# A change to a kernel

A Trainium2 kernel in Tile. Each change is traced through the code before it is run; then its result is given, and at the end why.

## The inputs

From the reference program:

~~~python
D_MODEL = 1024
BATCH = 1
SEQ = 1024
DEPTH = 2
GRID_W = 64
CTX_LEN = 256
MIX_WIDTH = D_MODEL
F_GROUPS = 4
F_CH = MIX_WIDTH // 2 // F_GROUPS
F_WIDTH = F_GROUPS * F_CH
H_DIFF = 4
DH = MIX_WIDTH // 2 // H_DIFF // 2
DV = 2 * DH
QK_WIDTH = H_DIFF * 2 * DH
ATT_WIDTH = H_DIFF * DV
F0 = 0
Q0 = F0 + F_WIDTH
K0 = Q0 + QK_WIDTH
V0 = K0 + QK_WIDTH
G0 = V0 + ATT_WIDTH
EVEN_IN = G0 + MIX_WIDTH
CONV_WIDTH = MIX_WIDTH
CONV_K = 3
ODD_IN = 4 * CONV_WIDTH
N_EVEN = (DEPTH + 1) // 2
N_ODD = DEPTH // 2
ROPE_BASE = 10000.0
Q_BLOCK = 128
EPS = 1e-6
ATTN_SCALE = DH ** -0.5
DEPTH_2 = 1
D_RG = D_MODEL
RG_BLOCK_W = 256
RG_BLOCKS = D_RG // RG_BLOCK_W
CONV_W = 4
RG_C = 8.0
HG_EXPAND = 128
HG_HEADS = D_MODEL // HG_EXPAND
HG_DK = HG_EXPAND
HG_DV = D_MODEL // HG_HEADS
HG_CHUNK = 32
F_MIN = 1e-30
D_FF = 4 * D_MODEL
NORM_EPS = 1e-6
SPLIT_SIZES = (D_RG, D_RG, HG_HEADS * HG_DK, HG_HEADS * HG_DK, HG_HEADS * HG_DV, HG_HEADS * HG_DV, D_MODEL, D_MODEL)
def setup_inputs(seed=0):
    out = dict(first_inputs(seed))
    for name, value in second_inputs(seed + 1).items():
        if name != "x":
            out[name + "_2"] = value
    return out
def setup_inputs(seed=0):
    import zlib
    import numpy as np
    out = dict(_drawn_inputs(seed))
    spreads = {}
    factors = {'even_q_norm': 8.0,
     'even_k_norm': 8.0,
     'even_lambda_q1': 8.0,
     'even_lambda_q2': 3.228,
     'even_subln': 6.681,
     'norm_mix_2': 7.257,
     'b_r_2': 45.131,
     'b_i_2': 35.306,
     'hg_norm_2': 24.88,
     'norm_mlp_2': 18.59,
     'norm_final_2': 7.419,
     'conv_b_2': 6.322}
    for name, (base, spread) in spreads.items():
        noise = np.random.default_rng([zlib.crc32(name.encode()), seed]).standard_normal(out[name].shape)
        drawn = base * np.exp(spread * noise) if base else spread * noise
        out[name] = __import__('jax').numpy.asarray(drawn.astype(out[name].dtype))
    for name, factor in factors.items():
        out[name] = (out[name] * factor).astype(out[name].dtype)
    return out
~~~

## The kernel

This version passes the check below. Parts that the changes do not touch are left out, as marked.

~~~python
import math
from contextlib import ExitStack
import numpy as np
import concourse.bass as bass
import concourse.tile as tile
from concourse import mybir
from concourse._compat import with_exitstack
F32 = mybir.dt.float32
F32R = mybir.dt.float32r
U32 = mybir.dt.uint32
AF = mybir.ActivationFunctionType
ALU = mybir.AluOpType
AX = mybir.AxisListType
PSUM = bass.MemoryType.PSUM
DRAM = bass.MemoryType.DRAM
P = 128
N = 1024
HN = 512
NCTX = 256
NK = N + NCTX
KT = 8
EPS = 1e-6
F_MIN = 1e-30
LAM_INIT = 0.8 - 0.6 * math.exp(0.0)
_COLS = {}
_ncol = 0
for _n, _w in (
    ("norm_g", 16), ("ada_b", 48), ("odd_conv_w", 24), ("norm_mix", 8), ("conv_w", 32),
    ("conv_b", 8), ("b_r", 8), ("b_i", 8), ("lam", 8), ("lb", 8), ("norm_mlp", 8),
    ("norm_final", 8), ("hg_norm", 1), ("subln", 1), ("q_norm", 1), ("k_norm", 1),
):
# ... lines 32 to 38 stand in the diff
    dbg = dbg or {}
    V, A, G, TE, SY = nc.vector, nc.scalar, nc.gpsimd, nc.tensor, nc.sync
    def dump(name, ap):
        if name in dbg:
            SY.dma_start(out=dbg[name], in_=ap)
    const = ctx.enter_context(tc.tile_pool(name="const", bufs=1))
    dr = ctx.enter_context(tc.tile_pool(name="dr", bufs=1, space=DRAM))
    cols = const.tile([P, NCOL], F32, name="cols")
    SY.dma_start(out=cols, in_=t["cols"])
    def col(name, i=0, n=1):
        o = _COLS[name][0]
        return cols[:, o + i : o + i + n]
    ident = const.tile([P, P], F32, name="ident")
    SY.dma_start(out=ident, in_=t["ident"])
    ones = const.tile([P, P], F32, name="ones")
    G.memset(ones, 1.0)
    bones = const.tile([P, P], F32, name="bones")
    G.memset(bones, 0.0)
    G.memset(bones[0:64, 0:64], 1.0)
    G.memset(bones[64:128, 64:128], 1.0)
    epsc = const.tile([P, 1], F32, name="epsc")
    G.memset(epsc, EPS)
    onec = const.tile([P, 1], F32, name="onec")
# ... lines 62 to 71 stand in the diff
    fo_d = dr.tile([4, P, N], F32, name="fo_d")
    y_d = dr.tile([7, P, N], F32, name="y_d")
# ... lines 74 to 86 stand in the diff
        for i, (ah, al, bh, bl) in enumerate(pairs):
            TE.matmul(ps, ah, bh, start=(first and i == 0), stop=False)
            TE.matmul(ps, ah, bl, start=False, stop=False)
            TE.matmul(ps, al, bh, start=False, stop=(last and i == n - 1))
    def wx(w, X, half, k):
        wh, wl = w
        xh, xl = X[half]
        return wh[:, k * P : (k + 1) * P], wl[:, k * P : (k + 1) * P], xh[:, k, :], xl[:, k, :]
    def gemm(psp, w, X, half, tag="g"):
        ps = psp.tile([P, HN], F32, tag=tag, name="ps_" + tag)
        mm3(ps, [wx(w, X, half, k) for k in range(KT)])
        return ps
    def newton_rstd(ss, n, wk, w=HN, bufs=2):
        r0 = wk.tile([P, w], F32, tag="nr%d" % w, bufs=bufs, name="nr_r")
        A.activation(r0, ss, AF.Abs_reciprocal_sqrt, bias=epsc, scale=1.0 / n)
        v = wk.tile([P, w], F32, tag="nr%d" % w, bufs=bufs, name="nr_v")
        V.tensor_scalar(out=v, in0=ss, scalar1=1.0 / n, scalar2=EPS, op0=ALU.mult, op1=ALU.add)
        r = wk.tile([P, w], F32, tag="rr%d" % w, bufs=2, name="nr_o")
        A.activation(r, r0, AF.Square)
        V.tensor_tensor(out=r, in0=r, in1=v, op=ALU.mult)
        V.scalar_tensor_tensor(out=r, in0=r, scalar=-3.0, in1=r0, op0=ALU.add, op1=ALU.mult)
        return r
# ... lines 109 to 120 stand in the diff
    class Stats:
        def __init__(self, wk):
            self.wk, self.n, self.sqs = wk, 0, []
            self.acc = wk.tile([P, HN], F32, tag="acc", name="acc", bufs=2)
        def add(self, x):
            self.n += 1
            if self.n == 1:
                A.activation(self.acc, x, AF.Square)
                return
            sq = self.wk.tile([P, HN], F32, tag="sq", name="sq", bufs=2)
            A.activation(sq, x, AF.Square)
            if self.n < KT:
                G.tensor_tensor(out=self.acc, in0=self.acc, in1=sq, op=ALU.add)
            else:
                self.last = sq
        def rstd(self, psp, tag="g"):
# ... lines 137 to 141 left out
    def residual_gemm(wsrc, X, xprev, gate, xnew, psp, wk, store, after):
        st = [Stats(wk) for _ in range(2)]
        for grp in GROUPS:
            ws = [load_w(wsrc[m]) for m in grp]
            for half in range(2):
                cs = slice(half * HN, (half + 1) * HN)
# ... lines 148 to 159 left out
                if grp[-1] == KT - 1:
                    with tc.high_priority(offset=120):
                        after(half, st[half])
    adac = const.tile([P, 48], F32, name="adac")
    adax = const.tile([P, 16], F32, name="adax")
    s0 = const.tile([P, 8], F32, name="s0")
    s0c = const.tile([P, 8], F32, name="s0c")
    s1 = const.tile([P, 8], F32, name="s1")
    s2 = const.tile([P, 8], F32, name="s2")
    s3 = const.tile([P, 8], F32, name="s3")
    s4 = const.tile([P, 8], F32, name="s4")
    for s_, nm in ((s2, "norm_mix"), (s3, "norm_mlp"), (s4, "norm_final")):
        V.tensor_scalar(out=s_, in0=col(nm, 0, 8), scalar1=-0.5, scalar2=None, op0=ALU.mult)
    lamneg = const.tile([P, 1], F32, name="lamneg")
    qs = const.tile([P, 8, 4, 2], F32, name="qs")
    def scale_cols(dst, sc, g):
        V.tensor_scalar(out=dst, in0=sc, scalar1=-0.5, scalar2=-0.5, op0=ALU.mult, op1=ALU.add)
        V.tensor_tensor(out=dst, in0=dst, in1=g, op=ALU.mult)
# ... lines 178 to 246 stand in the diff
            lj = wk.tile([P, 64], F32, tag="lj", name="lj", bufs=1)
            for j in range(2):
                V.scalar_tensor_tensor(out=lj, in0=lq[:, 2 * j, :], scalar=1.0, in1=lq[:, 2 * j + 1, :],
                                       op0=ALU.mult, op1=ALU.mult, accum_out=lsum[:, j : j + 1])
            lexp = wk.tile([P, 2], F32, tag="lexp", name="lexp", bufs=1)
            A.activation(lexp, lsum, AF.Exp)
            V.tensor_tensor(out=lamneg, in0=lexp[:, 1:2], in1=lexp[:, 0:1], op=ALU.subtract)
            V.tensor_scalar(out=lamneg, in0=lamneg, scalar1=-LAM_INIT, scalar2=None, op0=ALU.add)
        dump("hh0", h[0][0].bitcast(F32))
        hcp = sa.enter_context(tc.tile_pool(name="hcp", bufs=1))
        hch = hcp.tile([P, KT, NCTX], F32R, name="hch")
        hcl = hcp.tile([P, KT, NCTX], F32R, name="hcl")
        with ExitStack() as sc_:
            wk = sc_.enter_context(tc.tile_pool(name="wkc0", bufs=2))
            V.tensor_tensor(out=adax, in0=adax, in1=col("ada_b", 0, 16), op=ALU.add)
            scale_cols(s0c, adax[:, 8:16], col("norm_g", 0, 8))
            xc = wk.tile([P, KT, NCTX], F32, tag="xc", name="xc", bufs=1)
            SY.dma_start(out=xc, in_=t["ctxT"].rearrange("k p n -> p k n"))
            ps = psp.tile([P, HN], F32, tag="g6", name="ps_nc")
            for k in range(KT):
                sq = wk.tile([P, HN], F32, tag="sq", name="sqc", bufs=3)
                A.activation(sq[:, :NCTX], xc[:, k, :], AF.Square)
                TE.matmul(ps[:, :NCTX], ones, sq[:, :NCTX], start=(k == 0), stop=(k == KT - 1))
            r = newton_rstd(ps[:, :NCTX], float(N), wk, NCTX)
            for k in range(KT):
                norm_tile(xc[:, k, :], r, s0c[:, k : k + 1], adax[:, k : k + 1], hch[:, k, :], hcl[:, k, :], wk)
        with ExitStack() as skq:
            wk = skq.enter_context(tc.tile_pool(name="wkk", bufs=2))
            ropec = wk.tile([P, N], F32, tag="ropec", name="ropec", bufs=1)
            ropes = wk.tile([P, N], F32, tag="ropes", name="ropes", bufs=1)
            SY.dma_start(out=ropec, in_=t["ropec"])
            SY.dma_start(out=ropes, in_=t["ropes"])
            def t2(name, dt=F32):
                return wk.tile([P, HN], dt, tag="t2", name=name, bufs=10)
            def gps(i):
                return "g%d" % (i % 4 + 2)
            def rope(ps, g, cs, dst):
                kg = t2("kg")
# ... lines 285 to 293 stand in the diff
                for half in range(2):
                    cs = slice(half * HN, (half + 1) * HN)
                    ps = gemm(psp, w, h, half, tag=gps(2 * hd + half))
                    sq = t2("qsq")
                    A.activation(sq, ps, AF.Square)
                    for b in range(4):
                        TE.matmul(psq[:, half * 4 + b, hd, :], sq[:, b * P : (b + 1) * P], bones[:, 0:128:64], start=True, stop=True)
                    qq = t2("qq")
# ... lines 302 to 309 stand in the diff
            for hd in range(4):
                w = load_w(wsrc[8 + hd])
                for o, n, half in ((0, HN, 0), (HN, HN, 1), (N, NCTX, None)):
                    if half is None:
                        ps = psp.tile([P, HN], F32, tag=gps(ip), name="ps_kc")
                        mm3(ps[:, :n], [(w[0][:, k * P : (k + 1) * P], w[1][:, k * P : (k + 1) * P], hch[:, k, :], hcl[:, k, :]) for k in range(KT)])
                    else:
                        ps = gemm(psp, w, h, half, tag=gps(ip))
                    ip += 1
                    sq = t2("ksq")
                    A.activation(sq[:, :n], ps[:, :n], AF.Square)
                    pn = psp.tile([P, HN], F32, tag="g%d" % (ip % 2), name="ps_kn")
                    TE.matmul(pn[:, :n], bones, sq[:, :n], start=True, stop=True)
                    r = newton_rstd(pn[:, :n], 64.0, wk, n)
                    kk = t2("kk")
                    if half is None:
                        A.activation(kk[:, :n], ps[:, :n], AF.Copy, scale=col("k_norm"))
                    else:
                        rope(ps, col("k_norm"), slice(half * HN, (half + 1) * HN), kk)
# ... lines 329 to 336 stand in the diff
            dftl = wf.tile([P, 4, 2, 256], F32R, name="dftl", bufs=1)
            for i in range(4):
                ds_ = wf.tile([P, HN], F32, tag="ds", name="ds_", bufs=1)
                SY.dma_start(out=ds_, in_=t["dft"][i])
                split(ds_, dfth[:, i].rearrange("p a b -> p (a b)"), dftl[:, i].rearrange("p a b -> p (a b)"))
            dc = wf.tile([P, 256], F32, tag="dc", name="dc", bufs=1)
            SY.dma_start(out=dc, in_=t["dchan"])
            alt = wf.tile([P, HN], F32, tag="alt", name="alt", bufs=1)
            SY.dma_start(out=alt, in_=t["alt"].broadcast_to([P, HN]))
            for g in range(4):
                u = U[g]
                ue = wf.tile([P, HN + 1], F32, tag="ue", name="ue", bufs=1)
                uo = wf.tile([P, HN], F32, tag="uo", name="uo", bufs=1)
                V.tensor_tensor(out=ue[:, 1:HN], in0=u[:, 1:HN], in1=u[:, N - 1 : HN : -1], op=ALU.add)
                A.activation(ue[:, 0 : HN + 1 : HN], u[:, 0 : HN + 1 : HN], AF.Copy)
                V.tensor_tensor(out=uo[:, 1:HN], in0=u[:, 1:HN], in1=u[:, N - 1 : HN : -1], op=ALU.subtract)
# ... lines 353 to 360 left out
                jk = wf.tile([P, HN], F32, tag="pp", name="jk2", bufs=1)
# ... lines 362 to 375 left out
                fo = wf.tile([P, N], F32, tag="fo", name="fo", bufs=1)
# ... lines 377 to 394 left out
            for n2 in range(2):
                ws = [load_w(t["w_ev"][2 * n2 + i]) for i in range(2)]
                for tt in range(10):
                    ps = psp.tile([P, HN], F32, tag="g%d" % (tt % 6), name="ps_v")
                    prs = []
                    for k in range(KT):
                        if tt >= 8:
                            lh, ll = hch[:, k, (tt - 8) * P : (tt - 7) * P], hcl[:, k, (tt - 8) * P : (tt - 7) * P]
                        else:
                            hf, o = divmod(tt * P, HN)
                            lh, ll = h[hf][0][:, k, o : o + P], h[hf][1][:, k, o : o + P]
                        c0 = (k % 4) * 256
                        prs.append((lh, ll, ws[k // 4][0][:, c0 : c0 + 256], ws[k // 4][1][:, c0 : c0 + 256]))
                    mm3(ps[:, :256], prs)
                    vh = wf.tile([P, 256], F32R, tag="t1", name="vh", bufs=4)
                    vl = wf.tile([P, 256], F32R, tag="t1", name="vl", bufs=4)
# ... lines 411 to 542 stand in the diff
    ph = ctx.enter_context(ExitStack())
    wn = ph.enter_context(tc.tile_pool(name="wn", bufs=2))
    e2b = ph.enter_context(tc.tile_pool(name="e2b", bufs=2))
    def e2at(name, dt=F32):
        return e2a.tile([P, KT, HN], dt, tag="e", name=name)
    def e2bt(name, dt=F32):
        return e2b.tile([P, KT, HN], dt, tag="e", name=name)
    def hpair(alloc, name):
        return alloc(name + "h", F32R), alloc(name + "l", F32R)
    x1 = [e2at("x1_%d" % i) for i in range(2)]
    h1 = []
    def after(half, st):
        r = st.rstd(psp, "c")
        hp = hpair(e2bt if half == 0 else e1t, "h1_%d" % half)
        for k in range(KT):
            norm_tile(x1[half][:, k, :], r, s1[:, k : k + 1], adac[:, 24 + k : 25 + k], hp[0][:, k, :], hp[1][:, k, :], wn)
# ... lines 559 to 562 left out
    with ExitStack() as sd:
        wd = sd.enter_context(tc.tile_pool(name="wkd", bufs=1))
        for ct in range(KT):
            wb = [load_w(t["w_oi"][s * 8 + ct]) for s in (1, 2)]
# ... lines 567 to 575 left out
            wb = [load_w(t["w_oi"][s * 8 + ct]) for s in (3, 0)]
            for half in range(2):
                pg = gemm(psp, wb[0], h1, half)
                pb = gemm(psp, wb[1], h1, half)
                sg = wk.tile([P, HN], F32, tag="t2", name="sgo", bufs=4)
# ... lines 581 to 603 left out
    with ExitStack() as sr:
# ... lines 605 to 611 left out
        A.activation(la, la, AF.Exp, scale=-1.0)
        V.tensor_scalar(out=lw, in0=la, scalar1=2.0, scalar2=None, op0=ALU.add)
        V.reciprocal(out=lw, in_=lw)
        V.tensor_tensor(out=lw, in0=la, in1=lw, op=ALU.mult)
        V.tensor_tensor(out=lz, in0=lw, in1=lw, op=ALU.mult)
# ... lines 617 to 620 left out
        V.scalar_tensor_tensor(out=lp, in0=lp, scalar=2.0, in1=lw, op0=ALU.mult, op1=ALU.mult)
        V.tensor_scalar(out=sp, in0=col("lam", 0, 8), scalar1=-1.0, scalar2=0.0, op0=ALU.mult, op1=ALU.max)
        V.tensor_tensor(out=sp, in0=sp, in1=lp, op=ALU.add)
        V.tensor_scalar(out=sp, in0=sp, scalar1=4.0, scalar2=None, op0=ALU.mult)
        for b in range(4):
# ... lines 626 to 650 left out
            for j in range(2):
                ct = 2 * b + j
                gts = []
                for gi, nm in ((0, "b_r"), (1, "b_i")):
                    gt = wr.tile([P, N], F32, tag="gt", name="gt", bufs=4)
                    for half in range(2):
                        cs = slice(half * HN, (half + 1) * HN)
                        ps = psp.tile([P, HN], F32, tag="c", name="ps_gt")
                        prs = []
                        for k in range(2):
                            c0 = ((gi * 2 + j) * 2 + k) * P
# ... lines 662 to 680 left out
                for half in range(2):
                    cs = slice(half * HN, (half + 1) * HN)
# ... lines 683 to 691 left out
    wh_ = hp_.enter_context(tc.tile_pool(name="wkh", bufs=1))
# ... lines 693 to 696 left out
    V.tensor_tensor(out=sm1, in0=col("lb", 0, 8), in1=col("lb", 0, 8), op=ALU.subtract)
    A.activation(sm1, sm1, AF.Exp)
    V.reciprocal(out=oml, in_=sm1)
    V.tensor_tensor(out=sm1, in0=sm1, in1=oml, op=ALU.mult)
    V.tensor_tensor(out=lb, in0=sm1, in1=sm1, op=ALU.subtract)
    V.tensor_scalar(out=lb, in0=lb, scalar1=0.0, scalar2=1.0, op0=ALU.max, op1=ALU.min)
    V.tensor_scalar(out=oml, in0=lb, scalar1=-1.0, scalar2=1.0, op0=ALU.mult, op1=ALU.add)
    V.tensor_scalar(out=hgc, in0=col("hg_norm"), scalar1=-0.5, scalar2=None, op0=ALU.mult)
    msk = wh_.tile([P, 5, 256], F32, name="msk")
    SY.dma_start(out=msk, in_=t["masks"])
# ... lines 707 to 710 left out
    for hd in range(8):
# ... lines 712 to 715 left out
        for half in range(2):
            cs = slice(half * HN, (half + 1) * HN)
# ... lines 718 to 724 left out
        for half in range(2):
            cs = slice(half * HN, (half + 1) * HN)
            ps = gemm(psp, w, h2, half)
            A.activation(qq[:, cs], ps, AF.Silu)
        if hd % 2 == 0:
            ws = [load_w(t["w_hv"][hd + i]) for i in range(2)]
# ... lines 731 to 738 left out
        vh = vt[:, :, (hd % 2) * P : (hd % 2) * P + P]
# ... lines 740 to 742 left out
        fe, fo = fv[:, :, 0], fv[:, :, 1]
        rf = wh_.tile([P, HN], F32, tag="rf", name="rf", bufs=1)
        V.reciprocal(out=rf, in_=fo)
        V.tensor_tensor(out=qv[:, :, 1], in0=qv[:, :, 1], in1=fo, op=ALU.mult)
        V.tensor_tensor(out=kv[:, :, 1], in0=kv[:, :, 1], in1=rf, op=ALU.mult)
        def diag_scores():
            ps = psp.tile([P, HN], F32, tag="c", name="ps_lv")
            pv = ps[:, :256].rearrange("p (c u) -> p c u", c=8)
# ... lines 751 to 757 left out
        ps = diag_scores()
        V.tensor_tensor(out=p32, in0=ps, in1=msk[:, 0, :], op=ALU.mult)
        T = wh_.tile([P, HN], F32, tag="T", name="T2", bufs=2)
        G.tensor_tensor(out=T, in0=fe, in1=fo, op=ALU.mult)
        V.tensor_tensor(out=qv, in0=qv, in1=fe.unsqueeze(2).broadcast_to([P, HN, 2]), op=ALU.mult)
        V.tensor_tensor(out=kv, in0=kv, in1=fo.unsqueeze(2).broadcast_to([P, HN, 2]), op=ALU.mult)
        Pm = Pb[0]
        b = 2
        for lev in range(6):
# ... lines 767 to 769 left out
            elif b == 32:
                ps = psp.tile([P, HN], F32, tag="c", name="ps_32")
                pv = ps[:, :256].rearrange("p (c u) -> p c u", c=8)
                for c in range(8):
                    for g in (0, 2):
                        s_ = c * P + g * 32
# ... lines 776 to 782 left out
            else:
                ps = psp.tile([P, HN], F32, tag="c", name="ps_64")
                pv = ps.rearrange("p (c u) -> p c u", c=8)
# ... lines 786 to 789 left out
            nb = N // (2 * b)
# ... lines 791 to 800 left out
        for c0 in (0, 4):
            cn = min(4, 7 - c0)
            pt = psp.tile([P, 4, P], F32, tag="c", name="ps_ke")
# ... lines 804 to 807 left out
        for c0 in (0, 4):
# ... lines 809 to 821 left out
        for half in range(2):
            po = psp.tile([P, 4, P], F32, tag="c", name="ps_ho")
# ... lines 824 to 829 left out
            if "o2" in dbg:
                od = wk.tile([P, HN], F32, tag="t2", name="od", bufs=4)
                V.tensor_copy(od, pof)
                SY.dma_start(out=dbg["o2"][hd][:, half * HN : (half + 1) * HN], in_=od)
            sq = wh_.tile([P, HN], F32, tag="sq", name="hsq", bufs=2)
            A.activation(sq, pof, AF.Square)
            pn = psp.tile([P, HN], F32, tag="c", name="ps_hn")
# ... lines 837 to 850 left out
    wn = ctx.enter_context(tc.tile_pool(name="wn2", bufs=2))
# ... lines 852 to 854 left out
    for half in range(2):
# ... lines 856 to 868 left out
        st = [Stats(wn) for _ in range(2)]
# ... lines 870 to 927 left out
    ], axis=1)
# ... lines 929 to 946 left out
    half = 32
    freqs = (f(10000.0) ** (-np.arange(0, half, 2, dtype=f) / f(half))).astype(f)
    pr = np.repeat(np.arange(N // 64, dtype=f), 64)
    pc = np.tile(np.arange(64, dtype=f), N // 64)
    rc, rs = np.zeros((P, N), f), np.zeros((P, N), f)
# ... lines 952 to 955 left out
        rs[p] = np.sin(ang) * (-1.0 if d % 32 < 16 else 1.0)
# ... lines 957 to 963 left out
    sc = 1.0 / math.sqrt(N * P)
# ... lines 965 to 967 left out
    ms = [((si // 2 == ti // 2) & (si <= ti)).astype(f)]
# ... lines 969 to 989 left out
~~~

## The check

Each version is built for the chip and then run in the instruction-level simulator with its race detector on. The run must end, and the outputs must be finite and agree with the reference within bounds. A version can fail by a data race, a semaphore race, a deadlock, NaN or inf, wrong values, a read of memory that it has not written, or a refusal by the build. The simulator fills memory that was never written with NaN and refuses most reads of bytes that still belong to an earlier tile. Tile gives a tile its slot at its first write; tiles of one tag take their slots in the order in which the code first writes them, while other ready work may be reordered; a deadlock over slots is found when the kernel is built.

## Change 1, to the kernel above

~~~diff
--- before.py
+++ after.py
@@ -32,7 +32,7 @@
     _COLS[_n] = (_ncol, _w)
     _ncol += _w
 NCOL = _ncol
-AOFF = (450, 450, 300, 150)
+CFG = dict(manual=0, gfirst=2)
 @with_exitstack
 def hybrid_stack(ctx: ExitStack, tc: tile.TileContext, t, out, dbg=None):
     nc = tc.nc
@@ -62,10 +62,8 @@
     G.memset(onec, 1.0)
     x1_d = dr.tile([KT, P, N], F32, name="x1_d")
     x2_d = dr.tile([KT, P, N], F32, name="x2_d")
-    kh_d = dr.tile([4, P, NK], F32, name="kh_d")
-    kl_d = dr.tile([4, P, NK], F32, name="kl_d")
-    qh_d = dr.tile([4, P, N], F32, name="qh_d")
-    ql_d = dr.tile([4, P, N], F32, name="ql_d")
+    k_d = dr.tile([4, 2, P, NK], F32, name="k_d")
+    q_d = dr.tile([4, 2, 2, P, 2, HN], F32, name="q_d")
     vh_d = dr.tile([10, P, 512], F32, name="vh_d")
     vl_d = dr.tile([10, P, 512], F32, name="vl_d")
     sg_d = dr.tile([4, P, N], F32, name="sg_d")
@@ -74,13 +72,17 @@
     class W:
         pool = None
         nb = (2, 3, 3)
-    def load_w(ap, lo=None):
-        ws = W.pool.tile([P, 1024], F32, tag="ws", name="ws", bufs=W.nb[0])
-        SY.dma_start(out=ws, in_=ap)
-        wh = W.pool.tile([P, 1024], F32R, tag="wh", name="wh", bufs=W.nb[1])
-        A.activation(wh, ws, AF.Copy)
-        wl = W.pool.tile([P, 1024], F32R, tag="wl", name="wl", bufs=W.nb[2])
-        (lo or V).tensor_tensor(out=wl, in0=ws, in1=wh.bitcast(F32), op=ALU.subtract)
+    def load_w(ap, parts=1, pool=None, nb=None):
+        pool, nb = pool or W.pool, nb or W.nb
+        ws = pool.tile([P, 1024], F32, tag="ws", name="ws", bufs=nb[0])
+        wh = pool.tile([P, 1024], F32R, tag="wh", name="wh", bufs=nb[1])
+        wl = pool.tile([P, 1024], F32R, tag="wl", name="wl", bufs=nb[2])
+        n = 1024 // parts
+        for i in range(parts):
+            c_ = slice(i * n, (i + 1) * n)
+            SY.dma_start(out=ws[:, c_], in_=ap[:, c_])
+            A.activation(wh[:, c_], ws[:, c_], AF.Copy)
+            V.tensor_tensor(out=wl[:, c_], in0=ws[:, c_], in1=wh[:, c_].bitcast(F32), op=ALU.subtract)
         return wh, wl
     def mm3(ps, pairs, first=True, last=True):
         n = len(pairs)
@@ -109,12 +111,16 @@
     def split(src, hi, lo):
         A.activation(hi, src, AF.Copy)
         V.tensor_tensor(out=lo, in0=src, in1=hi.bitcast(F32), op=ALU.subtract)
-    def norm_tile(x, r, s, sh, hh, hl, wk):
-        tt = wk.tile([P, x.shape[1]], F32, tag="nt", name="nt", bufs=2)
+    def norm_tile(x, r, s, sh, hh, hl, wk, pool=False):
+        w_ = x.shape[1]
+        tt = wk.tile([P, w_], F32, tag="nt%d" % w_, name="nt", bufs=2)
         V.scalar_tensor_tensor(out=tt, in0=x, scalar=s, in1=r, op0=ALU.mult, op1=ALU.mult)
+        if pool and sh is not None:
+            A.activation(tt, tt, AF.Identity, bias=sh)
+            sh = None
         if sh is None:
             A.activation(hh, tt, AF.Copy)
-            V.tensor_tensor(out=hl, in0=tt, in1=hh.bitcast(F32), op=ALU.subtract)
+            (G if pool else V).tensor_tensor(out=hl, in0=tt, in1=hh.bitcast(F32), op=ALU.subtract)
         else:
             A.activation(hh, tt, AF.Identity, bias=sh)
             V.scalar_tensor_tensor(out=hl, in0=tt, scalar=sh, in1=hh.bitcast(F32), op0=ALU.add, op1=ALU.subtract)
@@ -178,69 +184,87 @@
     e1 = ctx.enter_context(tc.tile_pool(name="e1", bufs=4))
     def e1t(name, dt=F32):
         return e1.tile([P, KT, HN], dt, tag="e", name=name)
-    W.pool = ctx.enter_context(tc.tile_pool(name="wp", bufs=3))
+    def gate_out(psp, wk, ps, i, half, nb=3):
+        cs = slice(half * HN, (half + 1) * HN)
+        sg = wk.tile([P, HN], F32, tag="sg", name="sg", bufs=nb)
+        A.activation(sg, ps, AF.Silu)
+        if i >= 4:
+            SY.dma_start(out=sg_d[i - 4][:, cs], in_=sg)
+        else:
+            fo = wk.tile([P, HN], F32, tag="sg", name="fol", bufs=nb)
+            SY.dma_start(out=fo, in_=fo_d[i][:, cs])
+            V.tensor_tensor(out=sg, in0=sg, in1=fo, op=ALU.mult)
+            SY.dma_start(out=y_d[i][:, cs], in_=sg)
     wsrc = t["w_even"]
     swap16 = [(j + 16) % 32 for j in range(32)]
     with ExitStack() as sa:
         psp = sa.enter_context(tc.tile_pool(name="psa", bufs=1, space=PSUM))
+        W.pool = sa.enter_context(tc.tile_pool(name="wp", bufs=3))
+        W.nb = (2, 3, 3)
         up_ = sa.enter_context(tc.tile_pool(name="up_", bufs=4))
         cbp = sa.enter_context(tc.tile_pool(name="cbp", bufs=1))
         cb = cbp.tile([P, N], F32, name="cb")
         cx = cbp.tile([P, N], F32, name="cx")
-        def ada_tile(layer, j, both=False):
+        def aw_tile(layer, j):
             aw = cbp.tile([P, 1024], F32, tag="aw", name="aw", bufs=3)
             SY.dma_start(out=aw, in_=t["adaT"][layer, j])
+            return aw
+        def ada_v(layer, j):
             jk = cbp.tile([P, N], F32, tag="jk", name="jk", bufs=1)
-            V.scalar_tensor_tensor(out=jk, in0=aw, scalar=1.0, in1=cb, op0=ALU.mult, op1=ALU.mult,
+            V.scalar_tensor_tensor(out=jk, in0=aw_tile(layer, j), scalar=1.0, in1=cb, op0=ALU.mult, op1=ALU.mult,
                                    accum_out=adac[:, layer * 24 + j : layer * 24 + j + 1])
-            if both:
-                G.tensor_tensor(out=aw, in0=aw, in1=cx, op=ALU.mult)
-                A.activation(aw, aw, AF.Copy, accum_out=adax[:, j : j + 1])
+        def ada_g(layer, j, cvec, dst):
+            aw = aw_tile(layer, j)
+            G.tensor_tensor(out=aw, in0=aw, in1=cvec, op=ALU.mult)
+            A.activation(aw, aw, AF.Copy, accum_out=dst)
         h = [(e1t("hh%d" % i, F32R), e1t("hl%d" % i, F32R)) for i in range(2)]
         with ExitStack() as s1_:
             xe = s1_.enter_context(tc.tile_pool(name="xe", bufs=2))
             wk = s1_.enter_context(tc.tile_pool(name="wkn", bufs=2))
             x0 = [xe.tile([P, KT, HN], F32, tag="x0", name="x0_%d" % i) for i in range(2)]
             SY.dma_start(out=cb, in_=t["c"].broadcast_to([P, N]))
-            for half in range(2):
+            def load_x(half):
                 for q in range(4):
                     SY.dma_start(out=x0[half][:, 2 * q : 2 * q + 2, :],
                                  in_=t["xT"][2 * q : 2 * q + 2, :, half * HN : (half + 1) * HN].rearrange("k p n -> p k n"))
-            SY.dma_start(out=cx, in_=t["c_ctx"].broadcast_to([P, N]))
+            load_x(0)
+            load_x(1)
             A.activation(cb, cb, AF.Silu)
-            F_W = []
             rs = []
             for half in range(2):
+                acc = wk.tile([P, HN], F32, tag="acc", name="acc0")
+                for k in range(KT):
+                    sq = wk.tile([P, HN], F32, tag="sq", name="sq0", bufs=2)
+                    A.activation(acc if k == 0 else sq, x0[half][:, k, :], AF.Square)
+                    if k > 0:
+                        V.tensor_tensor(out=acc, in0=acc, in1=sq, op=ALU.add)
                 ps = psp.tile([P, HN], F32, tag="g%d" % half, name="ps_n0")
-                for k in range(KT):
-                    sq = wk.tile([P, HN], F32, tag="sq", name="sq0", bufs=3)
-                    A.activation(sq, x0[half][:, k, :], AF.Square)
-                    TE.matmul(ps, ones, sq, start=(k == 0), stop=(k == KT - 1))
+                TE.matmul(ps, ones, acc, start=True, stop=True)
                 rs.append(newton_rstd(ps, float(N), wk))
-            A.activation(cx, cx, AF.Silu)
-            fps = {}
+            F_W, fps = [], {}
             for k in range(KT):
-                ada_tile(0, k, True)
-                ada_tile(0, 8 + k, True)
+                ada_v(0, k)
+                ada_v(0, 8 + k)
+                if k == 0:
+                    F_W = [load_w(wsrc[g], 4, *((xe, (1, 1, 1)) if g == 3 else ())) for g in range(4)]
+                    fps = {(g, half): psp.tile([P, HN], F32, tag="g%d" % (2 * g + half), name="ps_f") for g in range(4) for half in range(2)}
                 V.tensor_tensor(out=adac[:, k : k + 9 : 8], in0=adac[:, k : k + 9 : 8], in1=col("ada_b", 0, 16)[:, k : k + 9 : 8], op=ALU.add)
                 scale_cols(s0[:, k : k + 1], adac[:, 8 + k : 9 + k], col("norm_g", k))
+                norm_tile(x0[0][:, k, :], rs[0], s0[:, k : k + 1], adac[:, k : k + 1], h[0][0][:, k, :], h[0][1][:, k, :], wk)
+                norm_tile(x0[1][:, k, :], rs[1], s0[:, k : k + 1], adac[:, k : k + 1], h[1][0][:, k, :], h[1][1][:, k, :], wk, True)
                 for half in range(2):
-                    norm_tile(x0[half][:, k, :], rs[half], s0[:, k : k + 1], adac[:, k : k + 1], h[half][0][:, k, :], h[half][1][:, k, :], wk)
-                if k == 0:
-                    F_W = [load_w(wsrc[g]) for g in range(3)]
-                    fps = {(g, half): psp.tile([P, HN], F32, tag="g%d" % (2 * g + half), name="ps_f") for g in range(3) for half in range(2)}
-                for g in range(3):
-                    for half in range(2):
+                    for g in range(4):
                         mm3(fps[g, half], [wx(F_W[g], h, half, k)], first=(k == 0), last=(k == KT - 1))
             U = []
             for g in range(4):
                 u = up_.tile([P, N], F32, tag="U", name="U", bufs=4)
-                if g == 3:
-                    F_W.append(load_w(wsrc[3]))
                 for half in range(2):
-                    ps = fps[g, half] if g < 3 else gemm(psp, F_W[3], h, half, tag="g%d" % (6 + half))
-                    A.activation(u[:, half * HN : (half + 1) * HN], ps, AF.Copy)
+                    A.activation(u[:, half * HN : (half + 1) * HN], fps[g, half], AF.Copy)
                 U.append(u)
+            SY.dma_start(out=cx, in_=t["c_ctx"].broadcast_to([P, N]))
+            A.activation(cx, cx, AF.Silu)
+            for j in range(16):
+                ada_g(0, j, cx, adax[:, j : j + 1])
             lq = wk.tile([P, 4, 64], F32, tag="lq", name="lq", bufs=1)
             SY.dma_start(out=lq.rearrange("p a b -> p (a b)"), in_=t["lamv"].broadcast_to([P, 256]))
             lsum = wk.tile([P, 2], F32, tag="lsum", name="lsum", bufs=1)
@@ -285,9 +309,16 @@
                 A.activation(kg, ps, AF.Copy, scale=g)
                 sh = t2("ksh")
                 V.stream_shuffle(out=sh, in_=kg, mask=swap16)
-                V.tensor_tensor(out=sh, in0=sh, in1=ropes[:, cs], op=ALU.mult)
+                G.tensor_tensor(out=sh, in0=sh, in1=ropes[:, cs], op=ALU.mult)
                 G.tensor_tensor(out=kg, in0=kg, in1=ropec[:, cs], op=ALU.mult)
                 V.tensor_tensor(out=dst, in0=kg, in1=sh, op=ALU.add)
+            for j in range(16, 24):
+                ada_g(0, j, cb, adac[:, j : j + 1])
+            V.tensor_tensor(out=adac[:, 16:24], in0=adac[:, 16:24], in1=col("ada_b", 16, 8), op=ALU.add)
+            for j in range(24):
+                ada_g(1, j, cb, adac[:, 24 + j : 25 + j])
+            V.tensor_tensor(out=adac[:, 24:48], in0=adac[:, 24:48], in1=col("ada_b", 24, 24), op=ALU.add)
+            scale_cols(s1, adac[:, 32:40], col("norm_g", 8, 8))
             psq = psp.tile([P, 8, 4, 2], F32, tag="g0", name="psq")
             for hd in range(4):
                 w = load_w(wsrc[4 + hd])
@@ -302,8 +333,9 @@
                     rope(ps, col("q_norm"), cs, qq)
                     qh, ql = t2("qh", F32R), t2("ql", F32R)
                     split(qq, qh, ql)
-                    SY.dma_start(out=qh_d[hd][:, cs], in_=qh.bitcast(F32))
-                    SY.dma_start(out=ql_d[hd][:, cs], in_=ql.bitcast(F32))
+                    for od in range(2):
+                        SY.dma_start(out=q_d[hd, half, :, od * 64 : od * 64 + 64, od], in_=qh.bitcast(F32))
+                        SY.dma_start(out=q_d[hd, half, :, 64 - od * 64 : 128 - od * 64, od], in_=ql.bitcast(F32))
             r = newton_rstd(psq.rearrange("p a b c -> p (a b c)"), 64.0, wk, 64)
             V.tensor_scalar(out=qs.rearrange("p a b c -> p (a b c)"), in0=r, scalar1=-0.5 * 0.125, scalar2=None, op0=ALU.mult)
             ip = 0
@@ -329,8 +361,8 @@
                     V.scalar_tensor_tensor(out=kk[:, :n], in0=kk[:, :n], scalar=-0.5, in1=r, op0=ALU.mult, op1=ALU.mult)
                     kh, kl = t2("kh", F32R), t2("kl", F32R)
                     split(kk[:, :n], kh[:, :n], kl[:, :n])
-                    SY.dma_start(out=kh_d[hd][:, o : o + n], in_=kh[:, :n].bitcast(F32))
-                    SY.dma_start(out=kl_d[hd][:, o : o + n], in_=kl[:, :n].bitcast(F32))
+                    SY.dma_start(out=k_d[hd, :, 0:64, o : o + n], in_=kh[:, :n].bitcast(F32))
+                    SY.dma_start(out=k_d[hd, :, 64:128, o : o + n], in_=kl[:, :n].bitcast(F32))
         with ExitStack() as sf:
             wf = sf.enter_context(tc.tile_pool(name="wkf", bufs=2))
             dfth = wf.tile([P, 4, 2, 256], F32R, name="dfth", bufs=1)
@@ -411,132 +443,204 @@
                     split(ps[:, :256], vh, vl)
                     SY.dma_start(out=vh_d[tt][:, n2 * 256 : n2 * 256 + 256], in_=vh.bitcast(F32))
                     SY.dma_start(out=vl_d[tt][:, n2 * 256 : n2 * 256 + 256], in_=vl.bitcast(F32))
-        for j in range(16, 24):
-            ada_tile(0, j)
-        V.tensor_tensor(out=adac[:, 16:24], in0=adac[:, 16:24], in1=col("ada_b", 16, 8), op=ALU.add)
-        for j in range(24):
-            ada_tile(1, j)
-        V.tensor_tensor(out=adac[:, 24:48], in0=adac[:, 24:48], in1=col("ada_b", 24, 24), op=ALU.add)
-        scale_cols(s1, adac[:, 32:40], col("norm_g", 8, 8))
-    NQ = 2
+            for i in (4, 5, 6, 7, 0, 1, 2, 3)[: CFG["gfirst"]]:
+                w = load_w(wsrc[16 + i])
+                for half in range(2):
+                    gate_out(psp, wf, gemm(psp, w, h, half, tag="g%d" % half), i, half, 2)
     with ExitStack() as sb:
         st = sb.enter_context(tc.tile_pool(name="stk", bufs=2))
         ab = sb.enter_context(tc.tile_pool(name="ab", bufs=2))
         wk = sb.enter_context(tc.tile_pool(name="wkb", bufs=2))
         psp = sb.enter_context(tc.tile_pool(name="psb", bufs=1, space=PSUM))
+        W.pool = sb.enter_context(tc.tile_pool(name="wb", bufs=2))
+        W.nb = (1, 2, 2)
         subc = wk.tile([P, 1], F32, tag="subc", name="subc", bufs=1)
         V.tensor_scalar(out=subc, in0=col("subln"), scalar1=-0.5 * (1.0 - LAM_INIT), scalar2=None, op0=ALU.mult)
-        def gate_tile(i):
-            w = load_w(wsrc[16 + i])
-            for half in range(2):
-                cs = slice(half * HN, (half + 1) * HN)
-                ps = gemm(psp, w, h, half)
-                sg = wk.tile([P, HN], F32, tag="sg", name="sg")
-                A.activation(sg, ps, AF.Silu)
-                if i >= 4:
-                    SY.dma_start(out=sg_d[i - 4][:, cs], in_=sg)
-                else:
-                    fo = wk.tile([P, HN], F32, tag="fo", name="fol", bufs=1)
-                    SY.dma_start(out=fo, in_=fo_d[i][:, cs])
-                    V.tensor_tensor(out=sg, in0=sg, in1=fo, op=ALU.mult)
-                    SY.dma_start(out=y_d[i][:, cs], in_=sg)
-        y0 = None
-        for hd in range(4):
-            if hd == 0:
-                gate_tile(4)
-                gate_tile(5)
-                gate_tile(6)
-            elif hd == 1:
-                gate_tile(7)
-                gate_tile(0)
-                gate_tile(1)
-            elif hd == 2:
-                gate_tile(2)
-                gate_tile(3)
-            if hd == 3:
-                y0 = [(e1t("y0h%d" % i, F32R), e1t("y0l%d" % i, F32R)) for i in range(2)]
-                for half in range(2):
-                    for k in range(7):
-                        yt = wk.tile([P, HN], F32, tag="sg", name="yt")
-                        SY.dma_start(out=yt, in_=y_d[k][:, half * HN : (half + 1) * HN])
-                        split(yt, y0[half][0][:, k, :], y0[half][1][:, k, :])
-            with tc.high_priority(offset=AOFF[hd]):
-                kq = []
-                for m in range(2):
-                    ka = st.tile([P, NK], F32R, tag="ka", name="ka")
-                    kb = st.tile([P, NK], F32R, tag="kb", name="kb")
-                    qt = st.tile([P, N], F32R, tag="qt", name="qt")
-                    ms = slice(m * 64, m * 64 + 64)
-                    for r2 in range(2):
-                        G.dma_start(out=ka[r2 * 64 : r2 * 64 + 64], in_=kh_d[hd][ms])
-                        G.dma_start(out=kb[r2 * 64 : r2 * 64 + 64], in_=kl_d[hd][ms])
-                    G.dma_start(out=qt[0:64], in_=qh_d[hd][ms])
-                    G.dma_start(out=qt[64:128], in_=ql_d[hd][ms])
-                    kq.append((ka, kb, qt))
-                vh = st.tile([P, 10, P], F32R, tag="vh", name="vh", bufs=1)
-                vl = st.tile([P, 10, P], F32R, tag="vl", name="vl", bufs=1)
-                G.dma_start(out=vh, in_=vh_d[:, :, hd * P : (hd + 1) * P].rearrange("k p n -> p k n"))
-                G.dma_start(out=vl, in_=vl_d[:, :, hd * P : (hd + 1) * P].rearrange("k p n -> p k n"))
-                for half in range(2):
-                    o = wk.tile([P, HN], F32, tag="o", name="o")
-                    for qg in range(4 // NQ):
-                        ath = ab.tile([P, 10, NQ * P], F32R, tag="ath", name="ath", bufs=2)
-                        atl = ab.tile([P, 10, NQ * P], F32R, tag="atl", name="atl", bufs=1)
-                        for q in range(NQ):
-                            qb = half * 4 + qg * NQ + q
-                            qsl = slice(qb * P, (qb + 1) * P)
-                            es, zs = [], []
-                            pc = psp.tile([P, 2, 256], F32, tag="sc", name="ps_sc")
-                            for m in range(2):
-                                ka, kb, qt = kq[m]
-                                ps = psp.tile([P, N], F32, tag="s", name="ps_s", bufs=2)
-                                for dst, c0, n in ((pc[:, m, :], N, 256), (ps[:, 0:HN], 0, HN), (ps[:, HN:N], HN, HN)):
-                                    TE.matmul(dst, qt[:, qsl], ka[:, c0 : c0 + n], start=True, stop=False)
-                                    TE.matmul(dst, qt[:, qsl], kb[:, c0 : c0 + n], start=False, stop=True)
-                                mx = wk.tile([P, 4], F32, tag="mx", name="mx", bufs=4)
-                                V.tensor_reduce(out=mx[:, 0:1], in_=pc[:, m, :], axis=AX.X, op=ALU.max)
-                                V.tensor_reduce(out=mx[:, 1:2], in_=ps, axis=AX.X, op=ALU.max)
-                                V.tensor_tensor(out=mx[:, 2:3], in0=mx[:, 0:1], in1=mx[:, 1:2], op=ALU.max)
-                                sc = qs[:, qb, hd, m : m + 1]
-                                V.scalar_tensor_tensor(out=mx[:, 3:4], in0=mx[:, 2:3], scalar=-1.0, in1=sc, op0=ALU.mult, op1=ALU.mult)
-                                e = ab.tile([P, NK], F32, tag="e%d" % m, name="e%d" % m, bufs=2)
-                                z = wk.tile([P, 3], F32, tag="z", name="z", bufs=4)
-                                A.activation(e[:, N:NK], pc[:, m, :], AF.Exp, bias=mx[:, 3:4], scale=sc, accum_out=z[:, 0:1])
-                                A.activation(e[:, 0:N], ps, AF.Exp, bias=mx[:, 3:4], scale=sc, accum_out=z[:, 1:2])
-                                V.tensor_tensor(out=z[:, 2:3], in0=z[:, 0:1], in1=z[:, 1:2], op=ALU.add)
-                                V.reciprocal(out=z[:, 2:3], in_=z[:, 2:3])
-                                es.append(e)
-                                zs.append(z[:, 2:3])
-                            c1 = wk.tile([P, 1], F32, tag="c1", name="c1", bufs=4)
-                            V.tensor_tensor(out=c1, in0=zs[1], in1=lamneg, op=ALU.mult)
-                            G.tensor_scalar(out=es[0], in0=es[0], scalar1=zs[0], scalar2=1.0, op0=ALU.mult, op1=ALU.mult)
-                            V.scalar_tensor_tensor(out=es[1], in0=es[1], scalar=c1, in1=es[0], op0=ALU.mult, op1=ALU.add)
-                            for k0 in range(0, 10, 4):
-                                kn = min(4, 10 - k0)
-                                pt = psp.tile([P, 4, P], F32, tag="t", name="ps_t")
-                                for k in range(kn):
-                                    TE.transpose(pt[:, k, :], es[1][:, (k0 + k) * P : (k0 + k + 1) * P], ident)
-                                hi = ath[:, k0 : k0 + kn, q * P : (q + 1) * P]
-                                A.activation(hi, pt[:, 0:kn, :], AF.Copy)
-                                V.tensor_tensor(out=atl[:, k0 : k0 + kn, q * P : (q + 1) * P], in0=pt[:, 0:kn, :], in1=hi.bitcast(F32), op=ALU.subtract)
-                        po = psp.tile([P, NQ * P], F32, tag="o", name="ps_o")
-                        mm3(po, [(vh[:, k, :], vl[:, k, :], ath[:, k, :], atl[:, k, :]) for k in range(10)])
-                        A.activation(o[:, qg * NQ * P : (qg + 1) * NQ * P], po, AF.Copy)
-                    if "o" in dbg:
-                        SY.dma_start(out=dbg["o"][hd][:, half * HN : (half + 1) * HN], in_=o)
-                    sq = wk.tile([P, HN], F32, tag="rr512", name="osq", bufs=2)
-                    A.activation(sq, o, AF.Square)
-                    pn = psp.tile([P, HN], F32, tag="o", name="ps_on")
-                    TE.matmul(pn, ones, sq, start=True, stop=True)
-                    r = newton_rstd(pn, float(P), wk)
-                    sg = wk.tile([P, HN], F32, tag="sgl", name="sgl", bufs=1)
-                    SY.dma_start(out=sg, in_=sg_d[hd][:, half * HN : (half + 1) * HN])
-                    V.scalar_tensor_tensor(out=o, in0=o, scalar=subc, in1=r, op0=ALU.mult, op1=ALU.mult)
-                    V.tensor_tensor(out=o, in0=o, in1=sg, op=ALU.mult)
-                    if hd < 3:
-                        SY.dma_start(out=y_d[4 + hd][:, half * HN : (half + 1) * HN], in_=o)
-                    else:
-                        split(o, y0[half][0][:, 7, :], y0[half][1][:, 7, :])
+        NU = 32
+        kt_, qt_, vt_ = {}, {}, {}
+        def load_k(hd, m):
+            k_ = st.tile([P, NK], F32R, tag="k", name="kst", bufs=3)
+            G.dma_start(out=k_, in_=k_d[hd, m])
+            kt_[hd, m] = k_
+        def load_q(hd, half):
+            for m in range(2):
+                q_ = st.tile([P, 2, HN], F32R, tag="q", name="qst", bufs=4)
+                G.dma_start(out=q_, in_=q_d[hd, half, m])
+                qt_[hd, half, m] = q_
+        def load_v(hd):
+            vh = st.tile([P, 10, P], F32R, tag="vh", name="vh", bufs=1)
+            vl = st.tile([P, 10, P], F32R, tag="vl", name="vl", bufs=1)
+            G.dma_start(out=vh, in_=vh_d[:, :, hd * P : (hd + 1) * P].rearrange("k p n -> p k n"))
+            G.dma_start(out=vl, in_=vl_d[:, :, hd * P : (hd + 1) * P].rearrange("k p n -> p k n"))
+            vt_[hd] = (vh, vl)
+        GATES = [4, 5, 6, 7, 0, 1, 2, 3][CFG["gfirst"] :]
+        gw = {}
+        def gate_w(i):
+            gw[i] = load_w(wsrc[16 + i])
+        def gate_mm(ps, i, half, k0, k1):
+            mm3(ps, [wx(gw[i], h, half, k) for k in range(k0, k1)], first=(k0 == 0), last=(k1 == KT))
+        s_, e_, z_, mx_, at_, o_ = {}, {}, {}, {}, {}, {}
+        def scores(u, m):
+            hd, qb = divmod(u, 8)
+            half, b = divmod(qb, 4)
+            k_, q_ = kt_[hd, m], qt_[hd, half, m]
+            ps = psp.tile([P, 3 * HN], F32, tag="s", name="ps_s", bufs=2)
+            for c0, n in ((0, HN), (HN, HN), (N, NCTX)):
+                for od in range(2):
+                    TE.matmul(ps[:, c0 : c0 + n], q_[:, od, b * P : (b + 1) * P], k_[:, c0 : c0 + n], start=(od == 0), stop=(od == 1))
+            s_[u, m] = ps[:, 0:NK]
+        def maxes(u, m):
+            hd, qb = divmod(u, 8)
+            mx = wk.tile([P, 2], F32, tag="mx", name="mx", bufs=4)
+            V.tensor_reduce(out=mx[:, 0:1], in_=s_[u, m], axis=AX.X, op=ALU.max)
+            V.scalar_tensor_tensor(out=mx[:, 1:2], in0=mx[:, 0:1], scalar=-1.0, in1=qs[:, qb, hd, m : m + 1], op0=ALU.mult, op1=ALU.mult)
+            mx_[u, m] = mx
+        def expo(u, m):
+            hd, qb = divmod(u, 8)
+            e = ab.tile([P, NK], F32, tag="e%d" % m, name="e%d" % m, bufs=1 + m)
+            z = wk.tile([P, 2], F32, tag="z", name="z", bufs=6)
+            A.activation(e, s_.pop((u, m)), AF.Exp, bias=mx_.pop((u, m))[:, 1:2], scale=qs[:, qb, hd, m : m + 1], accum_out=z[:, 0:1])
+            e_[u, m], z_[u, m] = e, z
+        def weigh0(u):
+            V.reciprocal(out=z_[u, 0][:, 1:2], in_=z_[u, 0][:, 0:1])
+            G.tensor_scalar(out=e_[u, 0], in0=e_[u, 0], scalar1=z_[u, 0][:, 1:2], scalar2=1.0, op0=ALU.mult, op1=ALU.mult)
+        def weigh1(u):
+            z = z_[u, 1]
+            V.reciprocal(out=z[:, 1:2], in_=z[:, 0:1])
+            V.tensor_tensor(out=z[:, 1:2], in0=z[:, 1:2], in1=lamneg, op=ALU.mult)
+        def combine(u):
+            V.scalar_tensor_tensor(out=e_[u, 1], in0=e_[u, 1], scalar=z_[u, 1][:, 1:2], in1=e_[u, 0], op0=ALU.mult, op1=ALU.add)
+        tp_ = {}
+        def trans(u, i):
+            if i == 0 and u % 2 == 0:
+                at_[u // 2] = (ab.tile([P, 10, 2 * P], F32R, tag="ath", name="ath", bufs=2), ab.tile([P, 10, 2 * P], F32R, tag="atl", name="atl", bufs=2))
+            k0 = 4 * i
+            kn = min(4, 10 - k0)
+            pt = psp.tile([P, 4, P], F32, tag="t", name="ps_t")
+            for k in range(kn):
+                TE.transpose(pt[:, k, :], e_[u, 1][:, (k0 + k) * P : (k0 + k + 1) * P], ident)
+            tp_[u, i] = (pt, k0, kn)
+        def tcopy(u, i):
+            pt, k0, kn = tp_[u, i]
+            A.activation(at_[u // 2][0][:, k0 : k0 + kn, (u % 2) * P : (u % 2 + 1) * P], pt[:, 0:kn, :], AF.Copy)
+        def tlow(u, i):
+            pt, k0, kn = tp_.pop((u, i))
+            sl = (slice(None), slice(k0, k0 + kn), slice((u % 2) * P, (u % 2 + 1) * P))
+            V.tensor_tensor(out=at_[u // 2][1][sl], in0=pt[:, 0:kn, :], in1=at_[u // 2][0][sl].bitcast(F32), op=ALU.subtract)
+        def pv(j, po, k0, k1):
+            vh, vl = vt_[j // 4]
+            ath, atl = at_[j]
+            mm3(po, [(vh[:, k, :], vl[:, k, :], ath[:, k, :], atl[:, k, :]) for k in range(k0, k1)], first=(k0 == 0), last=(k1 == 10))
+        y0, stored = [], [(half, k) for half in range(2) for k in range(4)]
+        def half_end(hd, half):
+            cs = slice(half * HN, (half + 1) * HN)
+            o = o_.pop((hd, half))
+            if "o" in dbg:
+                SY.dma_start(out=dbg["o"][hd][:, cs], in_=o)
+            sg = wk.tile([P, HN], F32, tag="sgl", name="sgl", bufs=1)
+            SY.dma_start(out=sg, in_=sg_d[hd][:, cs])
+            sq = wk.tile([P, HN], F32, tag="rr512", name="osq", bufs=2)
+            A.activation(sq, o, AF.Square)
+            pn = psp.tile([P, HN], F32, tag="g", name="ps_on")
+            TE.matmul(pn, ones, sq, start=True, stop=True)
+            r = newton_rstd(pn, float(P), wk)
+            V.scalar_tensor_tensor(out=o, in0=o, scalar=subc, in1=r, op0=ALU.mult, op1=ALU.mult)
+            V.tensor_tensor(out=o, in0=o, in1=sg, op=ALU.mult)
+            if not y0:
+                SY.dma_start(out=y_d[4 + hd][:, cs], in_=o)
+                stored.append((half, 4 + hd))
+            else:
+                split(o, y0[half][0][:, 4 + hd, :], y0[half][1][:, 4 + hd, :])
+        def load_y0():
+            for i in range(2):
+                y0.append((e1t("y0h%d" % i, F32R), e1t("y0l%d" % i, F32R)))
+            for half, k in stored:
+                yt = wk.tile([P, HN], F32, tag="sg", name="yt", bufs=3)
+                SY.dma_start(out=yt, in_=y_d[k][:, half * HN : (half + 1) * HN])
+                split(yt, y0[half][0][:, k, :], y0[half][1][:, k, :])
+        for m in range(2):
+            load_k(0, m)
+        load_q(0, 0)
+        load_v(0)
+        load_q(0, 1)
+        units = [(i, half) for i in GATES for half in range(2)]
+        if units:
+            gate_w(units[0][0])
+        gcur, gnext, gps, glate = None, 0, None, None
+        for i in range(NU + 4):
+            u, p = i, i - 1
+            if u < NU:
+                hd, qb = divmod(u, 8)
+                if hd < 3:
+                    if qb == 1:
+                        load_k(hd + 1, 0)
+                    if qb == 4:
+                        load_q(hd + 1, 0)
+                    if qb == 7:
+                        load_k(hd + 1, 1)
+                if hd > 0 and qb == 1:
+                    load_q(hd, 1)
+                if hd > 0 and qb == 3:
+                    load_v(hd)
+            if p >= 0 and p < NU:
+                combine(p)
+            if u < NU:
+                scores(u, 0)
+                maxes(u, 0)
+                scores(u, 1)
+            if 0 <= p < NU:
+                trans(p, 0)
+                tcopy(p, 0)
+            if u < NU:
+                expo(u, 0)
+                maxes(u, 1)
+                expo(u, 1)
+            if 0 <= p < NU:
+                tlow(p, 0)
+            if u < NU:
+                weigh0(u)
+            j = (i - 3) // 2
+            po = None
+            if i >= 3 and i % 2 == 1 and j < NU // 2:
+                po = psp.tile([P, 2 * P], F32, tag="g", name="ps_o")
+                pv(j, po, 0, 6)
+            elif gnext < len(units):
+                gi, ghalf = units[gnext]
+                gps = psp.tile([P, HN], F32, tag="g", name="ps_g")
+                gate_mm(gps, gi, ghalf, 0, 4)
+            if 0 <= p < NU:
+                trans(p, 1)
+                tcopy(p, 1)
+                tlow(p, 1)
+            if u < NU:
+                weigh1(u)
+            if po is not None:
+                pv(j, po, 6, 10)
+                hd_, pr = divmod(j, 4)
+                if pr % 2 == 0:
+                    o_[hd_, pr // 2] = wk.tile([P, HN], F32, tag="o", name="o", bufs=2)
+                A.activation(o_[hd_, pr // 2][:, (pr % 2) * 256 : (pr % 2 + 1) * 256], po, AF.Copy)
+                at_.pop(j)
+            elif gps is not None:
+                gate_mm(gps, gi, ghalf, 4, 8)
+            if 0 <= p < NU:
+                trans(p, 2)
+                tcopy(p, 2)
+                tlow(p, 2)
+            if gps is not None:
+                gate_out(psp, wk, gps, gi, ghalf)
+                gps = None
+                gnext += 1
+                if gnext < len(units) and units[gnext][1] == 0:
+                    gate_w(units[gnext][0])
+                if gnext == len(units):
+                    load_y0()
+            if po is not None and (j % 4) % 2 == 1:
+                half_end(hd_, pr // 2)
+    if "STOPA" in dbg:
+        return
+    W.pool = ctx.enter_context(tc.tile_pool(name="wc", bufs=3))
+    W.nb = (2, 3, 3)
     wk = ctx.enter_context(tc.tile_pool(name="wkc", bufs=4))
     psp = ctx.enter_context(tc.tile_pool(name="psc", bufs=4, space=PSUM))
     e2a = ctx.enter_context(tc.tile_pool(name="e2a", bufs=2))
~~~

### Trace

1. Hunks in order.
- `AOFF` gives way to `CFG`, with `gfirst=2`.
- DRAM tiles: `k_d` [4,2,128,1280] and `q_d` [4,2,2,128,2,512] replace four tiles.
- `load_w` gains `parts`, `pool`, `nb`; tags ws, wh, wl.
- `norm_tile`: tag nt by width; a `pool` path with GpSimd.
- `W.pool` becomes wp inside `sa`, wb (1,2,2) inside `sb`, wc afterwards; new `gate_out`, `ada_v`, `ada_g`.
- First norm: `acc` sum, eight `fps` tiles on g0..g7, fourth weight in `xe`, `cx` moved later.
- `rope`: one multiply moves to G; the ada tail moves into `skq`.
- Stores into `q_d` and `k_d`.
- Gates 4 and 5 computed inside `sf`.
- Attention rewritten as a 36-trip pipeline; PSUM tags s, t, g.

2. Removed blocks. The code has no hand-written semaphores, so no wait leaves with them; ordering comes from tile dependencies, which rules out a semaphore race in the printed lines.

3. Layouts. Is the hi/lo product complete? The destination `q_d[hd, half, :, od*64:od*64+64, od]` is [2,64,512]; the source [128,512] runs as (m, row, column), the same element order. For od=0, rows 0:64 hold qh and 64:128 hold ql; od=1 swaps them. `k_d[hd,m]` holds kh on 0:64 and kl on 64:128. od=0 gives qh·kh+ql·kl, od=1 gives ql·kh+qh·kl: all four terms, as before. Both row halves are written for both od, and k columns 0:512, 512:1024, 1024:1280 are all written. The DMA shapes differ in rank between the two sides; the Trainium skill does not say whether the builder takes that. Loads into F32R tiles stay on `G`, which the Trainium skill, "DMA: Bandwidth & Descriptors", requires for a casting DMA.

4. Phase A PSUM. g0..g7 take one bank each, eight in all. `ps_n0` on g0 and g1 is last read in `newton_rstd`, which depends only on `x0`, so `fps[0,*]` gets those banks. Each `fps` has its own bank with `first=(k == 0)`. All eight are released by the `U` copies before g6, g0 and g2..g5 are reused.

5. Phase A slots. Three weights fill wh and wl (3 slots each); the fourth goes to `xe` with its own tags. ws has 2 slots: the third weight waits for the first's subtracts, which need only that weight's DMA and copy. `sq` at k=0 is never written and so takes no slot. `acc` of half 0 and half 1 use two slots. Two `rr512` results fit bufs=2. `adax` columns 0..15 are written by `ada_g` before the `adax` add; `cb` is read-only after its Silu. The pool path computes tt+sh, then hi and lo, on SBUF operands legal for GpSimd.

6. Phase A space, KiB per partition, in `s1_`. e1 64; wp 8 slots × 4 = 32; up_ 16; cbp 4+4+12+4 = 24; xe 32+12 = 44; wkn acc 4, sq 4, nr 4, rr 4, nt 4, lq 1, lj 0.25 = 21.3; const about 2.9. The total is about 204, so in bytes: 65536+32768+16384+24576+45056+21504+256+64 = 206144, plus const (cols 784, three 512 tiles, small tiles about 750, about 3100) = about 209250. The Trainium skill, "SBUF — State Buffer", gives about 208 KiB usable, about 212,800 bytes; roughly 3.5 KiB remain. The `sf` scope gains sg 2×2 = 4 KiB; its tiles on lines 353 to 394 are left out, so that sum cannot be formed.

7. Phase B space. e1 64; stk k 3×5 = 15, q 4×4 = 16, vh and vl 10, together 41; ab e0 5, e1 10, ath 20, atl 20 = 55; wb 4+8+8 = 20; wkb sg 6, sgl 2, rr 4, nr 4, o 4 = 20; const 3. About 203.3 KiB. In bytes: 65536+41984+56320+20480+20480, small tags about 350, const 3100 = about 208250, under about 212,800. PSUM: s is 3 banks × 2, t 1, g 1: eight exactly. Each score matmul stays in one bank, at most 512 columns, started at od=0.

8. Slot e0, bufs 1. `expo(u,0)` waits for the release of e0 of u−1, last read by `combine(p)` at the top of the same trip. `combine` needs `weigh0` and `weigh1` from the trip before. Closed. e1 with 2 slots: unit u reuses the slot of u−2, last read by `trans(u-2, 2)` one trip earlier.

9. Slot t, bufs 1. `trans(p,1)` follows `tlow(p,0)` in code, and `trans(p,2)` follows `tlow(p,1)`; next trip's `trans(p,0)` follows `tlow(p,2)`. Slot s: `scores(u,0)` needs `expo(u-1,0)`, already traced. No backward wait.

10. K, Q, V slots. k (3 slots): (0,0), (0,1), then (1,0) at u=1. (1,1) at u=7 is traced before `scores(7,0)` and needs a slot that frees after it. The matmul does not depend on that load. On the Pool queue, `weigh0(7)` is later; the scheduler may place ready work around the waiting DMA, and even in code order `scores(7,0)` needs only s slots freed by `expo(6,*)`, whose e0 needs `weigh0(5)`, already ahead of it. No cycle. (2,0) at u=9 reuses (0,1), finished at u=7. q (4 slots): `load_q(1,0)` at u=4 reuses half 0, last read at u=3; `load_q(1,1)` at u=9 reuses tiles last read at u=7, first needed at u=12. V: j=3 runs at i=9, `load_v(1)` at u=11, j=4 later in i=11 reads `vt_[1]`. Likewise j=7 at 17, load at 19, j=8 at 19.

11. ath and atl, 2 slots. Pair j is written at i=2j+1 and 2j+2, read at i=2j+3. Pair j+2 is first written at i=2j+5, after that read. Last trip: j=15 at i=33; at i=35 j=16 fails the test and nothing runs.

12. Slot g and gates. Units are gates 6,7,0,1,2,3 × 2 halves = 12, run at i=0,1,2,4,…,20. `po` and `gps` never share a trip; `pn` follows the copy of `po`. `half_end(0,0)` at i=5 reads `sg_d[0]`, written in `sf`; hd=1 likewise. Gates 6 and 7 finish at i=4, long before i=21. `fo_d` comes from phase A.

13. `load_y0` at i=20. `half_end` has run at i=5, 9, 13, 17, so `stored` has k 0..3, 4 and 5 for both halves. i=21, 25, 29, 33 split into k=6 and 7 directly. All eight k are written per half. The y0 tiles take the e1 slots of `h`, whose last reader is `gate_mm` at i=20, traced before. `o` alternates over 2 slots, each released four trips before... the reuse comes eight trips after first write, and release falls at four trips after it.

14. Correction to step 13: `o` for a half is first written at i=3, 7, 11 and released at i=5, 9, 13, so the release comes two trips after the first write and reuse eight after. Closed. Softmax: one max over 1280 columns, z, `lamneg` factor and `qs` indices match the old arithmetic; k-tiles 8 and 9 still match context V.

15. Weighing. No certain fault was found. The open risks are refusals: SBUF within 4 to 5 KiB in two phases, the unsummed `sf` scope and later phases with wc, and the rank-mismatched stores. The riskiest new access is `expo(u, 0)` into single-slot e0, closed by `combine(p)` traced first in each trip. The forecast is a pass.

Verdict before the run: it passes the check (chance of passing: 62 in 100).

### Result

The version passed the check.

## Why change 1 passed

A near version produced NaN or inf:

~~~text
NonfiniteError: y_d_82 has 65536 nan elements, 100%
~~~

From that version to this one:

~~~diff
--- before.py
+++ after.py
@@ -532,5 +532,5 @@
             ath, atl = at_[j]
             mm3(po, [(vh[:, k, :], vl[:, k, :], ath[:, k, :], atl[:, k, :]) for k in range(k0, k1)], first=(k0 == 0), last=(k1 == 10))
-        y0 = []
+        y0, stored = [], [(half, k) for half in range(2) for k in range(4)]
         def half_end(hd, half):
             cs = slice(half * HN, (half + 1) * HN)
@@ -547,16 +547,16 @@
             V.scalar_tensor_tensor(out=o, in0=o, scalar=subc, in1=r, op0=ALU.mult, op1=ALU.mult)
             V.tensor_tensor(out=o, in0=o, in1=sg, op=ALU.mult)
-            if hd < 3:
+            if not y0:
                 SY.dma_start(out=y_d[4 + hd][:, cs], in_=o)
+                stored.append((half, 4 + hd))
             else:
-                split(o, y0[half][0][:, 7, :], y0[half][1][:, 7, :])
+                split(o, y0[half][0][:, 4 + hd, :], y0[half][1][:, 4 + hd, :])
         def load_y0():
             for i in range(2):
                 y0.append((e1t("y0h%d" % i, F32R), e1t("y0l%d" % i, F32R)))
-            for half in range(2):
-                for k in range(7):
-                    yt = wk.tile([P, HN], F32, tag="sg", name="yt", bufs=3)
-                    SY.dma_start(out=yt, in_=y_d[k][:, half * HN : (half + 1) * HN])
-                    split(yt, y0[half][0][:, k, :], y0[half][1][:, k, :])
+            for half, k in stored:
+                yt = wk.tile([P, HN], F32, tag="sg", name="yt", bufs=3)
+                SY.dma_start(out=yt, in_=y_d[k][:, half * HN : (half + 1) * HN])
+                split(yt, y0[half][0][:, k, :], y0[half][1][:, k, :])
         for m in range(2):
             load_k(0, m)
~~~

The easiest place to break was the timing of `load_y0` against `half_end`. With 12 gate units, `gnext == len(units)` is reached at i=20. By then `half_end` has run at i=5, 9, 13 and 17, so only heads 0 and 1 have stored `y_d[4]` and `y_d[5]`; head 2 finishes at i=21 and 25. The rule comes from the code and the checker: a DRAM tile may be read only after a write traced before the read, and unwritten memory holds NaN.

The passing version loads only `for half, k in stored`, and `stored.append((half, 4 + hd))` runs only after a store. Once `y0` exists, `if not y0` sends heads 2 and 3 straight to `y0[half][0][:, 4 + hd, :]`, so k=0 to 7 are all written.

The near version ran `for k in range(7)` at i=20 and read `y_d[6]` before `if hd < 3` stored it. The message counts 65536 NaN elements at 100%, which is one 128 × 512 load. It does not name the index, but `y_d[6]` is the only one of the seven slices with no store traced by i=20; the message does not show which of its two halves was read. The earlier kernel had the same `range(7)` loop, protected by `if hd == 3`, traced after head 2's stores. On a chip (not run) that load would return stale bytes.

The trace in hindsight. The forecast was right. Step 13 decided it: `stored` holds k 0 to 5 at i=20, and k=6 and 7 are split directly. Step 13's "release falls at four trips after it" was false; step 14 corrected it to two. Step 5's "`sq` at k=0 is never written" holds. Step 15 named e0 as riskiest; the near run points to `load_y0` instead. The result settles the open doubts for the build and simulator: SBUF space in every scope, including `sf` and `wc`, and the rank-mismatched stores to `q_d` and `k_d`. Step 6's "cols 784" was false: the listed widths sum to 188 columns, 752 bytes, which only widens the margin. Steps 6 and 7 used an estimated const total, and step 12 relied on left-out lines writing `fo_d`.

To carry over. When loops are merged into one software pipeline, work out the trip at which each reload from DRAM scratch is traced, and list which slices have been stored by that trip.
